# A change to a kernel

A Trainium2 kernel in Tile. Each change is traced through the code before it is run; then its result is given, and at the end why.

## The inputs

From the reference program:

~~~python
D_MODEL = 1024
BATCH = 1
SEQ = 1024
DEPTH = 1
GRID_W = 64
CTX_LEN = 256
N_MIXERS = 3
N_MOD = 6
NORM_EPS = 1e-6
FFN_HIDDEN = ((8 * D_MODEL + 3 * 256 - 1) // (3 * 256)) * 256
S5_GROUP_CH = 16
S5_GROUPS = D_MODEL // S5_GROUP_CH
S5_STATE = 64
SSD_D_INNER = 2 * D_MODEL
SSD_HEADDIM = 64
SSD_HEADS = SSD_D_INNER // SSD_HEADDIM
SSD_GROUPS = 8
SSD_HPG = SSD_HEADS // SSD_GROUPS
SSD_STATE = 128
SSD_CONV = 5
SSD_CHUNK = 128
SSD_BC_DIM = 2 * 2 * SSD_GROUPS * SSD_STATE
SSD_CONV_DIM = SSD_D_INNER + SSD_BC_DIM
SSD_IN_DIM = SSD_D_INNER + SSD_CONV_DIM + 2 * SSD_HEADS
NA_HEADS = 16
NA_HEAD_DIM = D_MODEL // NA_HEADS
NA_ROWS = 8
NA_COLS = 16
N_S5 = (DEPTH + N_MIXERS - 1) // N_MIXERS
N_SSD = (DEPTH + N_MIXERS - 2) // N_MIXERS
N_NA = (DEPTH + N_MIXERS - 3) // N_MIXERS
kernel_name = "hybrid_s5_ssd_natten_prefix_dit"
F32 = jnp.float32
~~~

The reference program's inputs, by name, type and shape:

~~~text
x: float32 [1, 1024, 1024]
c: float32 [1, 1024]
ctx: float32 [1, 256, 1024]
c_ctx: float32 [1024]
ada_w: float32 [1, 1024, 6144]
ada_b: float32 [1, 6144]
norm_mix: float32 [1, 1024]
norm_ffn: float32 [1, 1024]
norm_final: float32 [1024]
ffn_w1: float32 [1, 1024, 2816]
ffn_w3: float32 [1, 1024, 2816]
ffn_w2: float32 [1, 2816, 1024]
s5_lam_re: float32 [1, 2, 64, 64]
s5_lam_im: float32 [1, 2, 64, 64]
s5_log_step: float32 [1, 2, 64]
s5_b_re: float32 [1, 2, 64, 64, 16]
s5_b_im: float32 [1, 2, 64, 64, 16]
s5_c_re: float32 [1, 2, 64, 16, 64]
s5_c_im: float32 [1, 2, 64, 16, 64]
s5_d: float32 [1, 1024]
s5_w_glu: float32 [1, 1024, 1024]
s5_b_glu: float32 [1, 1024]
ssd_w_in: float32 [0, 1024, 8256]
ssd_conv_w: float32 [0, 5, 6144]
ssd_conv_b: float32 [0, 6144]
ssd_dt_bias: float32 [0, 2, 32]
ssd_a_log: float32 [0, 2, 32]
ssd_d: float32 [0, 32]
ssd_norm: float32 [0, 2048]
ssd_w_out: float32 [0, 2048, 1024]
na_w_qkv: float32 [0, 1024, 3072]
na_w_o: float32 [0, 1024, 1024]
na_rpb: float32 [0, 16, 15, 31]
~~~

## The kernel

This version passes the check below. Parts that the changes do not touch are left out, as marked.

~~~python
import math
from contextlib import ExitStack
from itertools import chain
import numpy as np
import concourse.bass as bass
import concourse.tile as tile
from concourse import mybir
F32 = mybir.dt.float32
R32 = mybir.dt.float32r
I32 = mybir.dt.int32
AF = mybir.ActivationFunctionType
OP = mybir.AluOpType
AX = mybir.AxisListType
P = 128
D = 1024
# ... lines 16 to 19 left out
T = 8
G = 64
HC = 16
# ... lines 23 to 27 left out
PROG1 = ("A22 B0 A26 C02 G1 A30 A34 C03 A40 K0 A44 A48 C10 K1 L2 A54 G2 C11 A60 F10 C12 F11 C13 T0 T1 T2 T3 A64 M0 M1 K2 R0 P0 Y0 Y1 K3 L3 R1 C20 P1 Y2 Y3 T4 T5 G3 T6 T7 C21 C22 C23 K4 R2 P2 Y4 Y5 K5 R3 P3 Y6 Y7 T8 T9 T10 T11 C30 C31 R4 P4 Y8 Y9 C32 C33 R5 P5 Y10 Y11 M2 m0 F30 F31")
PROG2 = ("k6 Z0 N0 Z1 Z2 D0 Z3 N1 k7 D1 Z4 H0 H1 K6 N2 D2 H2 K7 T12 T13 T14 T15 N3 Z5 D3 H3 N4 D4 z6 z7 I0 J0 I1 J1 w0 w1 l1 H4 N5 D5 I2 J2 H5 I3 J3 W0 W1 x0 x1 x2 x3"
         " Q6 H6 I4 J4 Q7 b0 I5 J5 H7 g03 g13 I6 J6 g23 g05 g15 I7 J7 V1 w20 w21 g26 x10 x11 x12 x13")
# ... lines 31 to 36 left out
def s5_ffn_kernel(tc, a, out):
    nc = tc.nc
    V, S, E, PE, SY = nc.vector, nc.scalar, nc.gpsimd, nc.tensor, nc.sync
    ctx = ExitStack()
    with ctx:
        ctx.enter_context(tc.manual_schedule())
        sb = ctx.enter_context(tc.tile_pool(name="sb", bufs=1))
        def region(tag, kb, dt=F32):
            return sb.tile([P, int(kb * 256)], dt, tag=tag, name=tag)
        def view(reg, kb, shape, parts=P):
            off = int(round(kb * 256))
            n = int(np.prod(shape))
            v = reg[:parts, off:off + n]
            if len(shape) > 1:
                names = "abcdef"[:len(shape)]
                v = v.rearrange(f"p ({' '.join(names)}) -> p {' '.join(names)}",
                                **{k: d for k, d in zip(names, shape)})
            return v
        ENG = {"S": S, "V": V, "E": E}
        R0 = region("r0", 7)
        RA = region("ra", 80.5)
        RU = region("ru", 40)
        RC = [region(f"c{i}", 16) for i in range(4)]
        RXa, RXc = region("rxa", 8), region("rxc", 8)
        RW = region("rw", 6)
        def bc(ap, axis, n):
            sh = list(ap.shape)
            sh.insert(axis, n)
            return ap.unsqueeze(axis).to_broadcast(sh)
        def tt(o, x, y, op, eng=V):
            eng.tensor_tensor(out=o, in0=x, in1=y, op=op)
        def stt(o, x, s, y, op0, op1, eng=V):
            eng.scalar_tensor_tensor(out=o, in0=x, scalar=s, in1=y, op0=op0, op1=op1)
        def ts(o, x, s1, op0, s2=None, op1=None, eng=V):
            if op1 is None:
                eng.tensor_scalar(out=o, in0=x, scalar1=s1, scalar2=None, op0=op0)
            else:
                eng.tensor_scalar(out=o, in0=x, scalar1=s1, scalar2=s2, op0=op0, op1=op1)
        MUL, ADD, SUB = OP.mult, OP.add, OP.subtract
        pos = [0.0]
        def small(shape, parts=P):
            v = view(R0, pos[0], shape, parts)
            pos[0] += int(np.prod(shape)) / 256
            assert pos[0] <= 7, pos[0]
            return v
        cpk = small([HC + 3 * P + HC + 4 + T + 16 + 8])
        ident, blk, sel = (cpk[:, HC + i * P:HC + (i + 1) * P] for i in range(3))
# ... lines 84 to 87 left out
        modb = small([6, T])[:, 0:2]
        nrm = small([2, T])
        S5 = int(round(pos[0] * 256))
        cols = small([2, 2, G])
        LS = small([2, 3, G])
        KD = small([2, 4, 2, HC])[:, 0]
        scs, sc3 = small([8, 2]), small([8, 3])
        rsb, mod2, epsc = small([P + 32]), small([2, T]), small([2])
        mcol = small([4, T])
        ssq, ss2, rt, rtt = small([T, 4]), small([T]), small([T]), small([T])
        frs = small([T])
# ... lines 99 to 105 stand in the diff
        psA = tc.tile_pool(name="psA", bufs=1, space=bass.MemoryType.PSUM, reuse_waits="tile")
        pA = psA.__enter__()
        def pool(name):
            p_ = tc.tile_pool(name=name, bufs=1, space=bass.MemoryType.PSUM, reuse_waits="tile")
            return p_, p_.__enter__()
        prow = pA.tile([P, 512], F32, tag="r3", name="prow")
        LTa = pA.tile([P, 512], F32, tag="r0", name="lta")
        LTb = pA.tile([P, 512], F32, tag="r1", name="ltb")
        lbt = pA.tile([P, 512], F32, tag="r4", name="lbt")
        V.memset(prow, 0.0)
        psW, pW = pool("psW")
        NW = [4]
        def pw(shape=(4, P)):
            return pW.tile([P] + list(shape), F32, tag="w", name="pw", bufs=NW[0])
        def pv2():
# ... lines 121 to 130 stand in the diff
        S.dma_start(modb, a["modb"])
        S.dma_start(nrm, a["nrm"])
        BXY = view(RC[0], 0, [2, 2, 2, 16, HC])
        SY.dma_start(BXY[:, 0], a["bxy"][:, 0])
        stage = [[view(r, kb, [2, 512]) for r, kb in ((RC[3], 0), (RC[3], 4), (RC[2], 0), (RC[2], 4), (RC[0], 8), (RC[0], 12),
                                                      (RA, 34), (RA, 38))],
                 [view(RA, 42 + 4 * i, [2, 512]) for i in range(8)]]
        adaw = a["ada_w"]
        def ada1_load(h):
            for k in range(8):
                SY.dma_start(stage[h][k], adaw[k * P:(k + 1) * P, 0:2048].rearrange("p (b n) -> p b n", b=2)[:, :, 512 * h:512 * h + 512])
        ada1_load(0)
        SY.dma_start(BXY[:, 1], a["bxy"][:, 1])
        ada1_load(1)
        def ps_(i):
            return (LTa, lbt)[i // 8][:, G * (i % 8):G * (i % 8) + G]
        def t_(i):
            return view(RA, 0.75 + 0.25 * i, [G])
        V.memset(epsc[:, 0:1], EPS)
        V.memset(epsc[:, 1:2], 1.0)
        S.activation(scs, sc2, AF.Silu)
# ... lines 152 to 171 stand in the diff
        lre, lim, lst = lamp[:, 0], lamp[:, 1], lamp[:, 2]
        k2, k1, p1, dt, k4, kp, pp, sp, cs, pr, lrep, limp, r2p, snp, ta_, tb_ = [ps_(i) for i in range(16)]
        k3, r1, pw2, be, al, rp, r2, u2, pw3, sn, q1, q2, tc_, td_ = [t_(i) for i in range(14)]
        E7 = [1 / 5040, 1 / 720, 1 / 120, 1 / 24, 1 / 6, 0.5, 1.0]
        V.tensor_copy(lrep, lre)
        V.tensor_copy(limp, lim)
        ts(k1, lst, LOG2E, MUL, MAGIC, ADD)
        tt(k2, lre, lrep, MUL)
        ts(k1, k1, MAGIC, SUB, -127.0, OP.max)
        tt(k3, lim, limp, MUL)
        ts(k1, k1, 127.0, OP.min)
        tt(k2, k2, k3, ADD)
        stt(r1, k1, -LN2H, lst, MUL, ADD)
        ts(pw2.bitcast(I32), k1, 127.0, ADD, 8388608.0, MUL)
        stt(r1, k1, -LN2L, r1, MUL, ADD)
        ts(p1, r1, E7[0], MUL)
        V.reciprocal(k2, k2)
# ... lines 189 to 195 left out
        ts(kp, al, LOG2E, MUL, MAGIC, ADD)
        ts(k4, be, 1 / (2 * math.pi), MUL, MAGIC, ADD)
        ts(kp, kp, MAGIC, SUB, -127.0, OP.max)
        ts(k4, k4, MAGIC, SUB)
        ts(kp, kp, 127.0, OP.min)
# ... lines 201 to 205 left out
        ts(pw3.bitcast(I32), kp, 127.0, ADD, 8388608.0, MUL)
        ts(r2p, r2, 0.5, MUL)
        ts(r2, r2, 0.5, MUL)
        ts(pp, rp, E7[0], MUL)
        tt(u2, r2, r2p, MUL)
        stt(pp, pp, E7[1], rp, ADD, MUL)
        ts(sp, u2, SC[6], MUL)
        ts(cs, u2, CC[7], MUL)
# ... lines 214 to 216 left out
            stt(cs, cs, CC[j + 1], u2, ADD, MUL)
        tt(pp, pp, pw3, MUL)
        stt(sn, sp, 1.0, r2, ADD, MUL)
        stt(cs, cs, CC[1], u2, ADD, MUL)
        V.tensor_copy(snp, sn)
        stt(pp, pw3, -1.0, pp, ADD, ADD)
        stt(q1, cs, 1.0, sn, ADD, MUL)
        stt(q2, sn, -2.0, snp, MUL, MUL)
# ... lines 225 to 241 stand in the diff
        tt(r1, ta_, tc_, ADD)
# ... lines 243 to 249 stand in the diff
            tt(a_, x, yr, MUL)
            tt(b_, x[:, :, ::-1], yi, MUL)
            tt(o[:, :, 0], a_[:, :, 0], b_[:, :, 0], SUB)
            tt(o[:, :, 1], a_[:, :, 1], b_[:, :, 1], ADD)
        def dup(pt, src):
            for d in range(2):
# ... lines 256 to 274 stand in the diff
            PE.matmul(pt, cid[:, d], CP[:, :, i] if d else CP[:, ::-1, i], start=True, stop=True)
# ... lines 276 to 283 stand in the diff
            m = x.shape[1]
            a_, b_ = (view(RA, kb, [m, 2, G]) for kb in (42, 43))
            yr, yi = (bc(bc(y[:, i], 1, 2), 1, m) for i in range(2))
            tt(a_, x, yr, MUL, E)
            tt(b_, x[:, :, ::-1], yi, MUL, E)
            tt(o[:, :, 0], a_[:, :, 0], b_[:, :, 0], SUB, E)
            tt(o[:, :, 1], a_[:, :, 1], b_[:, :, 1], ADD, E)
        LH = view(RXc, 0, [2, 3, G])
        SQ = [LS[:, 0], view(RXa, 7.25, [3, G]), LH[:, 0], LH[:, 1], LS[:, 1]]
        def power8():
            pt = pv2()[:, 0, 0:128].rearrange("p (r q d e) -> p r q d e", r=2, q=8, d=2)
            for gp in range(2):
                for d in range(2):
                    sl = slice(64 * d, 64 * d + 64)
                    PE.matmul(pt[64 * gp:64 * gp + 64, :, :, d], ident[:, sl],
                              PW[:, 7].rearrange("p r (q e t) -> p r q e t", q=8, t=2)[:, :, :, :, gp], start=True, stop=True)
            pt = pt.rearrange("p r q d e -> p r (q d e)")
            S.copy(SQ[0][:, 0::2], pt)
            S.activation(SQ[0][:, 1], pt[:, 1], AF.Copy, scale=-1.0)
            S.copy(LQ[0], SQ[0])
        def powers(*ps_):
            t2 = view(RXc, 3, [G])
# ... lines 306 to 316 left out
        def pw_full(n):
            pt = pv2()[:, 0].rearrange("p (t i d a) -> p t i d a", t=4, i=2, d=2)
            for gp in range(2):
                for d in range(2):
                    PE.matmul(pt[64 * gp:64 * gp + 64, :, :, d], ident[:, 64 * d:64 * d + 64], PW[:, 4 * n:4 * n + 4, :, gp::2],
                              start=True, stop=True)
            S.copy(PWF[:, 4 * n:4 * n + 4], pt)
# ... lines 324 to 326 left out
        BL1 = [view(RC[1], 4 * i, [8, T, HC]) for i in range(3)] + [view(RC[0], 8 + 4 * i, [8, T, HC]) for i in range(2)]
        BL2 = [view(r, kb, [8, T, HC]) for r, kb in ((RC[1], 12), (RXc, 4), (RC[3], 4))]
        Win = [view(RC[r], kb, [2, 4, P]) for r, kb in ((3, 0), (2, 0), (2, 4))]
        BB = view(RC[3], 8, [2, G, HC])
        def bls(hb):
            return BL1[hb % 5], BL2[hb % 3]
        def bl_make(hb, o2=None):
# ... lines 334 to 336 left out
            es = slice(64 * d + 8 * b, 64 * d + 8 * b + 8)
            for i in range(2):
                l_ = bc((LBP[hb][:, i] if hb in LBP else LB[:, i, :, es]).rearrange("p s g -> p g s"), 3, HC)
                tt(o2 if i and o2 is not None else bls(hb)[i], bc(BXY[:, b // 2 % 2, i, d, 8 * (b % 2):8 * (b % 2) + 8], 2, T), l_, MUL, E if hb in PMUL else V)
        LBP = {}
        def lb_psum(hb, eng=V):
            n, o = {0: (0, 0), 2: (0, 128), 4: (1, 384), 7: (0, 0), 9: (0, 128), 11: (1, 384), 12: (2, 384), 14: (0, 0),
                    15: (0, 128)}[hb]
            bank = (lbt, LTa, tq)[n]
            b, d = bd(hb)
            LBP[hb] = bank[:, o:o + 128].rearrange("p (i s g) -> p i s g", i=2, s=T)
            src = LB[:, :, :, 64 * d + 8 * b:64 * d + 8 * b + 8]
            if eng is S:
                S.copy(LBP[hb], src)
            else:
                eng.tensor_copy(LBP[hb], src)
# ... lines 353 to 357 left out
        def bl_tr(hb, copy=True):
# ... lines 359 to 361 left out
            for j in range(2):
                for i in range(4):
                    PE.transpose(pt[:, j, P * i:P * i + P], t1[:, 4 * j + i].rearrange("p s h -> p (s h)"), ident)
            if not copy:
                return pt, w_
            S.copy(w_.rearrange("p j i n -> p (j i n)"), pt.rearrange("p j n -> p (j n)"))
            bb_copy(hb)
        def bb_copy(hb):
            b, d = bd(hb)
            S.copy(BB[:, d, 8 * b:8 * b + 8], bls(hb)[0][:, :, 7 if d == 0 else 0])
        r4, mx = view(RA, 74, [4, P]), view(RA, 76, [2, 2, 32])
        def mix_rows():
            S.copy(r4, prow.rearrange("p (m n) -> p m n", m=4))
        def mix_turn():
            for m in range(4):
                PE.transpose(prow[:, P * m:P * m + P], r4[:, m], ident)
        def mix_scale(h):
            hs, pt = slice(4 * h, 4 * h + 4), prow.rearrange("p (m n) -> p m n", m=4)
            for r in range(2):
                tt(cb[:, r, :, hs], pt.rearrange("p m (b j q) -> p b j m q", b=2, j=2)[:, :, h, :, r], modb[:, 0:2, hs], ADD)
            stt(cb[:, :, 1, hs], cb[:, :, 1, hs], 1.0, bc(nrm[:, 0, hs], 1, 2), ADD, MUL)
            for r in range(2):
                tt(mx[:, r].rearrange("p b (j g) -> p b j g", g=T), bc(cb[:, r, :, hs], 3, T), bc(bc(msk, 1, 4), 1, 2), MUL)
        pcol = prow[:, 0:128].rearrange("p (r b g) -> p r b g", r=2, b=2)
        def mix_sel(h):
            PE.matmul(colp[:, :, 32 * h:32 * h + 32], sel, mx[:, 0], start=True, stop=True)
            PE.matmul(pcol, sel, mx, start=True, stop=True)
        def mix_cols(h, eng=V):
            o = cols[:, :, :, 32 * h:32 * h + 32]
            if eng is S:
                S.copy(o, pcol)
            else:
# ... lines 394 to 412 stand in the diff
        sx_ = [view(RA, STB * q + 2 * j, [512]) for q in range(2) for j in range(2)]
        stg = (stg + sl_ + (sx_ + stg[:4] + sl_) * 2 + (sx_ + stg[:4]) * 3)[:64]
        was = [max([j for j in range(i) if stg[j] is stg[i]], default=-1) for i in range(64)]
        ada_at = [0, 0]
        abr = view(RW, 4, [512], 8)
        SY.dma_start(abr, a["abr"])
        def ada_load(m):
            while ada_at[0] < min(64, m):
                i = ada_at[0]
                h, k, b = i // 32, i // 4 % 8, i % 4
                c0 = (2 + b) * D + 512 * h
                SY.dma_start(stg[i], adaw[k * P:(k + 1) * P, c0:c0 + 512])
                ada_at[0] += 1
        def ada(n):
            if ada_at[1] == 0:
                for b in range(4):
                    PE.matmul(pm[32 * b:32 * b + 2], ident[0:8, 2 * b:2 * b + 2], abr, start=True, stop=False, tile_position=(0, 32 * b))
            for i in range(ada_at[1], n):
                while ada_at[0] < 64 and was[ada_at[0]] < i:
                    ada_load(ada_at[0] + 1)
                h, k, b = i // 32, i // 4 % 8, i % 4
# ... lines 434 to 463 stand in the diff
        u_lat(1)
        u_ctx(1)
        bb_copy(0)
        bl_make(3)
        lb_psum(2)
        bl_make(2)
        bl_sum(2)
        bl_sum(3)
        SY.dma_start(BXY[:, 0], a["bxy"][:, 2])
        lb_psum(4)
        bl_make(4)
        bl_sum(4)
        bl_make(5)
        def sums(hb):
            b, d = bd(hb)
            for j in range(2):
                w, pv = Win[hb % 3][:, j], pv2()
# ... lines 481 to 488 stand in the diff
                if d == 0:
                    S.copy(st, pv)
                else:
                    S.copy(st[:, 159:31:-1], pv[:, 32:160])
                    S.copy(st[:, 31::-1], pv[:, 0:32])
        def rot_ops(dst, src, lq, e0, eng, tmps):
            n, ne = dst.shape[1], dst.shape[3]
            ta, tb = (t[:, :2 * n * ne].rearrange("p (s r e) -> p s r e", r=2, e=ne) for t in tmps)
            return [lambda: tt(ta, src, bc(bc(lq[:, 0, e0:e0 + ne], 1, 2), 1, n), MUL, eng),
                    lambda: tt(tb, src[:, :, ::-1], bc(lq[:, 1:3, e0:e0 + ne], 1, n), MUL, eng),
# ... lines 499 to 506 left out
        ptmp = [view(RXc, 2 + i, [256]) for i in range(2)]
# ... lines 508 to 526 left out
        def products(ta, tb, src, lq):
            lq = lq.rearrange("p r (q e) -> p q r e", q=4)
            tt(ta, src, bc(lq[:, :, 0], 2, 2), MUL)
            tt(tb, src[:, :, ::-1], lq[:, :, 1:3], MUL)
# ... lines 531 to 535 left out
        Cs = [view(RXc, kb, [2, 2, 2, 8, HC]) for kb in (4, 0)]
        def cs_load(q, eng=SY):
            eng.dma_start(Cs[q % 2], a["cxy"][:, q])
        def cs_sign(q):
            f = view(RXc, 4 - 4 * (q % 2), [1024])[:, 256:]
            S.activation(f, f, AF.Copy, scale=-1.0)
        MB = view(RXa, 0, [D])
        def cl_ops(q, part, ct, how):
            ri, d = divmod(part, 2)
            def prod(i, o, h=slice(0, 8), eng=E):
                tt(o, bc(Cs[q % 2][:, i, ri, d, h], 2, T),
                   bc(PWF[:, ::1 - 2 * d, i, d, 8 * q + h.start:8 * q + h.stop].rearrange("p t a -> p a t"), 3, HC), MUL, eng)
            def add():
                if how is PE:
                    for h in range(2):
                        hs, pc = slice(4 * h, 4 * h + 4), pw([512])
                        for i, src in enumerate((o, ct)):
                            PE.matmul(pc, ident, src[:, hs].rearrange("p g t h -> p (g t h)"), start=i == 0, stop=i == 1)
                        S.copy(o[:, hs].rearrange("p g t h -> p (g t h)"), pc)
                elif how is SY:
# ... lines 556 to 558 left out
            o = CL[q][:, ri, d]
# ... lines 560 to 572 left out
        ct_ = [view(r, kb, [8, T, HC]) for r, kb in ((RW, 0), (RC[3], 0), (RC[3], 4), (RA, STB))]
        cts = [[ct_[0], ct_[0], ct_[1], ct_[2]], [ct_[0], ct_[1], ct_[2], ct_[0]], [ct_[1], ct_[2], ct_[0], ct_[1]], [ct_[3], ct_[0]] * 2]
        CL0 = cl_ops(0, 0, cts[0][0], SY) + cl_ops(0, 1, cts[0][1], SY)
        CLAT = {12: 1, 13: 1, 14: 2}
        for hb in range(16):
            sums(hb)
            ada1(1, *ADA1.get(hb, ()))
# ... lines 580 to 586 left out
            if hb == 3:
                mix_turn()
            if hb == 4:
                mix_scale(1)
                mix_sel(1)
            if hb in RSL:
                rs_lat(RSL[hb])
            if hb == 4:
                mix_cols(1)
# ... lines 596 to 602 stand in the diff
                powers(1)
                SY.dma_start(BXY[:, 1], a["bxy"][:, 3])
            if hb in UACT:
                u_act(*UACT[hb])
            if hb in UCTX:
                u_ctx(UCTX[hb])
            if hb >= 1:
                pair(hb - 1, E if hb - 1 in PPAIR else V)
            if hb == 5:
# ... lines 612 to 618 left out
            if hb == 3:
                pw_mul(PW[:, 2:3], PW[:, 0:1], PW[:, 1])
                tt(KD.rearrange("p q g h -> p (q g) h"), bc(pat, 1, 8), bc(dcol, 2, HC), MUL, E)
            if hb == 4:
                pw_mul(PW[:, 4:6], PW[:, 0:2], PW[:, 3])
                pw_mul(PW[:, 6:7], PW[:, 2:3], PW[:, 3])
# ... lines 625 to 638 left out
        S.activation(pm, cpk[:, 0:1].to_broadcast([P, 512]), AF.Copy, scale=0.0)
# ... lines 640 to 646 left out
        sf = [LTa[:, 384:448], LTa[:, 448:512]]
        cs_load(1, S)
        def zeros(t):
            S.copy(t, cpk[:, 0:1].to_broadcast([P, 15 * HC]))
            return t
        kt = zeros(pA.tile([P, 15 * HC], F32, tag="r3", name="kt"))
        KX = [cpk[:, HC + P:HC + P + 15 * HC], cols.rearrange("p a b g -> p (a b g)")[:, 0:15 * HC]]
        KX += [view(RW, 4 + i, [15 * HC]) for i in range(2)]
        KQ = [view(RA, STB * (2 + i // 2) + 2 * (i % 2), [4, P]) for i in range(4)]
        KD_ = [dr.tile([P, 4, 15 * HC], F32, tag=f"kd{q}", name=f"kd{q}") for q in range(4)]
        BBn = [view(r, kb, [2, 2, 16, HC]) for r, kb in ((RC[3], 8), (RXa, 4))]
        def bb_turn(h):
            pts = []
            for ri in range(2):
                pt = pw([2, 16, HC])
                pts.append(pt)
                for gp in range(2):
                    ps = slice(64 * ri, 64 * ri + 64)
                    PE.matmul(pt[64 * gp:64 * gp + 64].rearrange("p d a h -> p (d a) h"), ident[ps, ps],
                              BB[ps, :, 32 * h + gp:32 * h + 32:2].rearrange("p d a h -> p d a h"), start=True, stop=True)
            return pts
        def bb_put(h, pts):
            for ri in range(2):
                S.copy(BBn[h][:, ri], pts[ri])
        def bb(q, d, ri, a_):
            return BBn[q // 2][:, ri, d, 8 * (q % 2) + a_]
        def k_mats(q, hq, kts):
            tiles = [(g_, 2 * gi + hq, kts[g_][32 * gi:32 * gi + HC], slice(64 * g_, 64 * g_ + 64), (64 * g_, 32 * gi))
                     for gi in range(4) for g_ in range(2)]
            for d, c0, c1, ts_ in ((1, 128, 240, slice(7, 0, -1)), (0, 0, 112, slice(6, None, -1))):
                for ri in range(2):
                    for g_, a_, kv, ps, tp in tiles:
                        PE.matmul(kv[:, c0:c1], bb(q, d, ri, a_)[ps], CL[q][ps, ri, d, a_, ts_], start=ri == 0, stop=ri == 1,
                                  tile_position=tp)
            for g_, a_, kv, ps, tp in tiles:
                l0 = 64 * g_ + HC * (tp[1] // 32)
                PE.matmul(kv[:, 112:128], ident[ps, l0:l0 + HC], KD[ps, q, hq], start=True, stop=False, tile_position=tp)
            for d in range(2):
                for ri in range(2):
                    for g_, a_, kv, ps, tp in tiles:
                        PE.matmul(kv[:, 112:128], bb(q, d, ri, a_)[ps], Cs[q % 2][ps, 0, ri, d, a_], start=False,
                                  stop=d + ri == 2, tile_position=tp)
            for g_ in range(2):
                gq, kx = 2 * hq + g_, KX[2 * hq + g_]
                S.copy(kx, kts[g_])
                S.dma_start(KD_[q][:, gq], kx)
        def toeplitz(u):
# ... lines 694 to 696 left out
            src = bass.AP(rows.tensor, rows.offset, [[HC, T], [n, 4 * HC], [1, P]])
            SY.dma_start(KQ[u % 4], src)
# ... lines 699 to 725 left out
        def fill(q, h, reg, kb):
            tmps = [view(reg, kb + i, [256]) for i in range(2)]
            st, c0 = STQ[q], 32 * h
            for e in (0, 8):
                rot(st[:, 32 + c0:63 + c0:2, :, e:e + 8], st[:, 31 + c0:62 + c0:2, :, e:e + 8], LS[:, 0], 16 * q + e, E, tmps)
        MBd = dr.tile([2, 2, 512], F32, tag="mbd", name="mbd")
        def mod_cols(part):
            r8 = view(RA, 0, [4, P])
            if part == 0:
                S.copy(r8, pm.rearrange("p (j n) -> p j n", j=4))
                for i in range(2):
                    SY.dma_start(MBd[i], r8[96 * i:96 * i + 2].rearrange("p j n -> p (j n)"))
            elif part == 1:
                pt = pw()
                for j in range(4):
                    PE.transpose(pt[:, j], r8[:, j], ident)
                for h in range(2):
                    S.copy(mcol[:, :, 4 * h:4 * h + 4].rearrange("p b j -> p j b"), pt[:, :, h:P:32])
            elif part == 2:
                E.tensor_copy(mod2[:, 0], mcol[:, 1])
                tt(mod2[:, 1], mcol[:, 2], epsc[:, 1:2].to_broadcast([P, T]), ADD, E)
                tt(mod2[:, 1], mod2[:, 1], nrm[:, 1], MUL, E)
        def mod_row(i):
            SY.dma_start(MB, MBd[i:i + 1].rearrange("o h n -> o (h n)").to_broadcast([P, D]))
        def turned(k, half, hs, eng):
# ... lines 751 to 753 left out
            src = STQ[k // 2][:, c1:c1 - n:-1, :, e:e + 4]
            if eng is S:
                S.copy(hs, src)
            else:
                eng.tensor_copy(hs, src)
        def flat(t):
            return t.rearrange("p t h -> p (t h)")
        def yview(k, gp):
            return Y[:, k].rearrange("p t (a e h) -> p e a t h", e=2, h=HC)[:, gp]
        def states_mm(k, pts, half, hs, start):
            for a_ in range(4):
                for ri in range(2):
                    for d in range(2):
                        cs_ = slice(64 * (half ^ d), 64 * (half ^ d) + 64)
                        c0 = 31 + 64 * half
                        for gp in range(2):
                            ps = slice(64 * gp, 64 * gp + 64)
                            st = hs[ps, :, ri, a_] if d else STQ[k // 2][ps, c0:c0 + 64, ri, 8 * (k % 2) + a_]
                            PE.matmul(flat(pts[gp][cs_, a_]), st, flat(CL[k // 2][ps, ri, d, 4 * (k % 2) + a_]),
                                      start=start and ri == 0, stop=ri == 1 and (start or a_ == 3))
        def states_all(k, pts, hs):
            for a_ in range(4):
                for ri in range(2):
                    for d in range(2):
                        for c in range(2):
                            cs_ = slice(64 * c, 64 * c + 64)
                            for gp in range(2):
                                ps = slice(64 * gp, 64 * gp + 64)
                                st = hs[ps, cs_, ri, a_] if d else STQ[k // 2][ps, 31 + 64 * c:95 + 64 * c, ri, 8 * (k % 2) + a_]
                                PE.matmul(flat(pts[gp][cs_, a_]), st, flat(CL[k // 2][ps, ri, d, 4 * (k % 2) + a_]),
                                          start=False, stop=a_ + ri + d == 5)
        def x_mm(k, pool):
            pts = [pool([4, T, HC]) for _ in range(2)]
            for a_ in range(4):
# ... lines 788 to 794 stand in the diff
        HSe = [view(r, kb, [64, 2, 4]) for r, kb in ((RC[3], 14), (RC[3], 12), (RC[3], 14), (RC[3], 12), (RA, 2), (RA, 0))]
        HSl = [view(RA, STB * (i // 3) + 4.125 + 2 * (i % 3), [64, 2, 4]) for i in range(6)]
        HSq = {6: view(RA, 0, [P, 2, 4]), 7: view(RA, STB, [P, 2, 4])}
        def run(prog):
            for w in prog.split():
                op, i = w[0], int(w[1:])
                if op == "A":
                    ada(i)
# ... lines 803 to 808 left out
                elif op == "K":
                    k_mats(*divmod(i, 2), KT.get(i) or [kt, zeros(pw([15 * HC])) if i < 4 else pm[:, 0:15 * HC]])
                elif op == "L":
                    cs_load(i, S)
                elif op == "G":
# ... lines 814 to 823 left out
                elif op == "T":
# ... lines 825 to 827 left out
                elif op == "Z":
# ... lines 829 to 831 left out
                elif op == "P":
                    inner[i] = x_mm(i, pw)
# ... lines 834 to 837 left out
                elif op == "Y":
                    S.copy(yview(i // 2, i % 2), inner[i // 2][i % 2])
                elif op == "N":
                    late[i] = [pe8([4, T, HC]) for _ in range(2)]
                    states_mm(i, late[i], 1, HSl[i], True)
                elif op == "D":
                    for gp, po in enumerate(late[i]):
                        tt(yview(i, gp), po, yview(i, gp), ADD)
                elif op == "H":
                    if i in late:
                        S.activation(Y[:, i], Y[:, i], AF.Gelu_apprx_tanh)
                    else:
                        for gp in range(2):
                            S.activation(yview(i, gp), inner[i][gp], AF.Gelu_apprx_tanh)
                elif op == "I":
                    if GH[0] is None:
                        GH[0] = tuple(view(region(t, 16, R32), 0, [4, 8, P]) for t in ("c1", "c0"))
# ... lines 855 to 857 left out
                elif op == "W":
# ... lines 859 to 861 left out
                    v = slice(1024 * i, 1024 * i + 1024)
                    split(wr0[i], (WR[0][0][:, v], WR[0][1][:, v]), E, V)
                elif op == "w":
                    cq, h = divmod(i, 10)
                    SY.dma_start(wr0[h], a["w_glu"][cq][:, 1024 * h:1024 * h + 1024])
                elif op == "b":
                    SY.dma_start(bglu, a["b_glu"].to_broadcast([P, D]))
# ... lines 869 to 872 left out
                elif op == "x":
                    gate(i % 10, slice(4 * (i // 10), 4 * (i // 10) + 4))
# ... lines 875 to 883 left out
        wr0 = [view(RXa, 4, [1024]), view(RW, 0, [1024])]
        bglu = view(RU, 32, [D])
        wraw = view(RXc, 0, [2048])
        def load_glu(cq):
            SY.dma_start(wraw, a["w_glu"][cq])
        def pe8(shape, tag="e", bufs=8):
            return pE.tile([P] + list(shape), F32, tag=tag, name="pe", bufs=bufs)
        def gt_hi(k, half, eng=S):
            pt = pe8([4, P])
            for i in range(4):
                PE.transpose(pt[:, i], Y[:, k, 4 * half + i], ident)
            if eng is S:
                S.copy(GH[half][0][:, :, k], pt)
# ... lines 897 to 904 left out
        def split(raw, hl, eng=V, ceng=S):
            if ceng is S:
                S.copy(hl[0], raw)
# ... lines 908 to 913 left out
        def gate(s, ks):
            y = Y[:, ks, s]
            n = y.shape[2] if len(y.shape) == 4 else 0
            g = MB.rearrange("p (k n) -> p k n", n=P)[:, ks]
            tt(y, y, bc(g, 2, n) if n else g, MUL, E)
        def glu_mm(cq, s, ks):
# ... lines 920 to 925 left out
            for k in ks[n:]:
                PE.matmul(pz, h_[:, k], wH[:, k], start=n == 0, stop=False)
                PE.matmul(pz, h_[:, k], wL[:, k], start=False, stop=False)
                PE.matmul(pz, l_[:, k], wH[:, k], start=False, stop=n == 7)
# ... lines 930 to 932 left out
        HOW = [[{"P": PE, "Y": SY, "E": E, "V": V}[c] for c in h] for h in HOWS.split()]
# ... lines 934 to 941 left out
        xs = [view(X1, 4 * i, [D]) for i in range(4)]
        for s in range(4):
            SY.dma_start(xs[s], xr[:, s])
        TT = [[view(GR, 32 + 16 * i + 8 * j, [4, 4, P]) for j in range(2)] for i in range(3)]
        def glu_unit(cq, s, *others):
# ... lines 947 to 949 left out
            cs_ = slice(cq * 256, cq * 256 + 256)
# ... lines 951 to 960 left out
            S.activation(o, y, AF.Square, accum_out=ssq[:, s, cq:cq + 1])
# ... lines 962 to 968 left out
        def rsqrt(o, x, t):
            ts(x, x, 1.0 / D, MUL, EPS, ADD)
            ts(o.bitcast(I32), x.bitcast(I32), 1, OP.logical_shift_right, 0x7fffffff, OP.bitwise_xor)
            ts(o, o, 0.68 * 2.0 ** -65, MUL)
# ... lines 973 to 976 left out
        def rms_steps(s0, s1):
            sl = slice(s0, s1)
            yield
            V.tensor_reduce(ss2[:, sl], ssq[:, sl], AX.X, ADD)
            rsqrt(rt[:, sl], ss2[:, sl], rtt[:, sl])
            yield
        def h2s(s, tbs, kk, eng=V):
            if eng is V:
                ts(tbs[kk], Y[:, 4 * kk:4 * kk + 4, s], rt[:, s:s + 1], MUL)
            else:
                tt(tbs[kk], Y[:, 4 * kk:4 * kk + 4, s], bc(rt[:, s:s + 1].to_broadcast([P, P]), 1, 4), MUL, eng)
# ... lines 988 to 992 left out
        def h2t_steps(s, pool, tbs, kk):
            h_, l_ = gh_(s)
            pt, tb, ks = pool([4, P]), tbs[kk], slice(4 * kk, 4 * kk + 4)
            for i in range(4):
                PE.transpose(pt[:, i], tb[:, i], ident)
# ... lines 998 to 1000 left out
            for i in range(4):
                k = 4 * kk + i
                if kk:
                    ts(tb[:, i], pt[:, i], mod2[:, 1, k:k + 1], MUL, mod2[:, 0, k:k + 1], ADD)
                else:
                    S.activation(tb[:, i], pt[:, i], AF.Identity, bias=mod2[:, 0, k:k + 1], scale=mod2[:, 1, k:k + 1])
            yield
            S.copy(h_[:, ks], tb)
# ... lines 1009 to 1016 left out
        def raw13(ft, a0=0, a1=4):
            SY.dma_start(wraw[:, 512 * a0:512 * a1], a["w13"][ft].rearrange("p w k n -> p (w k n)")[:, 512 * a0:512 * a1])
        tba = [[view(RXa, 4 * j + 2 * i, [4, P]) for i in range(2)] for j in range(2)]
        load_glu(3)
        for cq in range(4):
            for s in range(4):
                k = 4 * cq + s
                glu_unit(cq, s, *([gt_steps(k)] if cq < 2 else []))
                if cq < 2 and s % 2:
                    gate(slice(4, 8), slice(k - 1, k + 1))
                if cq == 0 and s in (1, 2):
                    v = slice(1024 * s - 1024, 1024 * s)
# ... lines 1029 to 1032 left out
                if cq == 3:
                    SY.dma_start(xs[s], xr[:, s + 4])
# ... lines 1035 to 1039 left out
        def t_split(o, x, eng):
            S.copy(o[0], x)
# ... lines 1042 to 1211 left out
        NFb = view(RXc, 0, [8, P])
        junk2 = view(RXc, 4, [2, 4, P])
        xn = [view(r, kb + 2 * i, [4, P]) for r, kb in ((RU, 32), (RXa, 4)) for i in range(2)]
        def fin_rms(s):
            r = frs[:, s:s + 1]
            tt(r, ssq[:, s, 0:1], ssq[:, s, 1:2], ADD)
            S.activation(r, r, AF.Sqrt, bias=epsc[:, 0:1], scale=1.0 / D)
        def fin_out(s, n):
            r, ks = frs[:, s:s + 1], slice(4 * n, 4 * n + 4)
            o = Y[:, ks, s]
            if n:
                V.reciprocal(r, r)
                stt(o, o, r, NFb[:, ks], MUL, MUL)
            else:
                o = xn[s % 4]
                S.activation(o, o, AF.Copy, scale=r)
            SY.dma_start(out.rearrange("(c s) (k n) -> c s k n", s=T, n=P)[:, s, ks], o)
# ... lines 1229 to 1264 left out
        for f in list(PAIRS) + [NFT - 2]:
            U = [("U", f, j) for j in range(7)]
            if f == NPL:
                seq += U
            else:
                M = {j: ("D", f - 2, j) for j in range(2, 7)}
                seq += U[:3] + [M[6], M[2], M[5], M[3], U[3], M[4]] + U[4:]
            if f in PAIRS:
                U = [("U", f + 1, j) for j in range(7)]
                n = 4 if f == NPL else 1
                seq += U[:n] + [("D", f, 1)] + U[n:n + 2] + [("D", f, 7)] + U[n + 2:]
        seq += [("U", NFT - 1, j) for j in range(7)]
        def produce(i):
# ... lines 1278 to 1281 left out
            if kind == "D":
# ... lines 1283 to 1311 left out
        UN = [sum(x[0] == "U" for x in seq[:i]) for i in range(len(seq))]
# ... lines 1313 to 1321 left out
        def d_mm(i):
# ... lines 1323 to 1325 left out
            for s, pd in d_banks(i, j):
                cs_ = slice(s * P, s * P + P)
                for n, (w, b) in enumerate(((gh, wh), (gh, wl), (gl, wh))):
                    PE.matmul(pd, w[:, cs_], b, start=j in (1, 2, 4) and n == 0, stop=n == 2,
# ... lines 1330 to 1345 left out
        def hi(o, x):
            S.copy(o[0], x)
        def lo(o, x, eng=V):
            tt(o[1], x, o[0].bitcast(F32), SUB, eng)
        def post_u(i, ft, j):
            pu, plain, f = u_bank(i), ft >= NFT - 2, ft % 2 == 0
            if j == 0:
                S.copy(t0, pu)
# ... lines 1354 to 1360 left out
            elif j == 4:
# ... lines 1362 to 1365 left out
                else:
# ... lines 1367 to 1369 left out
                    S.copy(rA if f else rC, pu)
            elif j == 5:
                tt(t0, pu, t0, ADD)
            else:
# ... lines 1374 to 1379 left out
                elif f:
                    tt(pu, t0, pu, MUL)
                    tt(rA, rA, pu, SUB)
                    S.copy(rB, pu)
# ... lines 1384 to 1422 left out
        for i, (kind, ft, j) in enumerate(seq):
            if i:
                (u_mm if kind == "U" else d_mm)(i)
            produce(i + 4)
            if kind == "D":
# ... lines 1428 to 1435 left out
            if kind == "U":
# ... lines 1437 to 1443 left out
        SY.dma_start(NFb.rearrange("p k n -> p (k n)"), a["norm_final"].to_broadcast([P, D]))
        down([NFT - 2, NFT - 1], True)
        psF.__exit__(None, None, None)
_SHAPE = (1, SEQ, D)
def layouts(i):
# ... lines 1449 to 1452 left out
    blk = np.kron(np.eye(8, dtype=np.float32), np.ones((HC, HC), np.float32))
# ... lines 1454 to 1459 left out
    cc = np.stack([f["c"].reshape(8, P), f["c_ctx"].reshape(8, P)]).transpose(2, 1, 0).reshape(P, 16)
    dd = f["s5_d"].reshape(4, 4, 2, 2, HC).transpose(3, 1, 4, 0, 2).reshape(P, 8)
    a["cpk"] = c(np.concatenate([np.zeros((P, HC), np.float32), ident, blk, sel, pat, sg, msk, cc, dd], 1))
    a["modb"] = c(f["ada_b"].reshape(6, 8, P)[:2].transpose(2, 0, 1))
    a["abr"] = c(f["ada_b"].reshape(6, 2, 512)[2:].reshape(8, 512))
    a["nrm"] = c(np.stack([f["norm_mix"].reshape(8, P), f["norm_ffn"].reshape(8, P)]).transpose(2, 0, 1))
    tr = lambda t: t[0].reshape(2, G, NS).transpose(0, 2, 1).reshape(P, G)
    ls = np.broadcast_to(f["s5_log_step"][0].reshape(2, 1, G), (2, NS, G)).reshape(P, G)
    a["lam"] = c(np.stack([tr(f["s5_lam_re"]), tr(f["s5_lam_im"]), ls], 1))
    br, bi = (f[n][0].reshape(P, NS, HC).transpose(1, 0, 2) for n in ("s5_b_re", "s5_b_im"))
    bxy = np.stack([np.concatenate([br, bi]), np.concatenate([bi, br])], 1).reshape(P, 2, 2, 4, 16, HC)
    a["bxy"] = c(bxy.transpose(0, 3, 1, 2, 4, 5))
    cr, ci = (f[n][0].transpose(3, 0, 1, 2).reshape(NS, 2, 4, 8, 2, HC).transpose(4, 0, 2, 1, 3, 5) for n in ("s5_c_re", "s5_c_im"))
# ... lines 1473 to 1479 stand in the diff
    a["b_glu"] = c(f["s5_b_glu"])
    w = np.stack([f["ffn_w1"][0], f["ffn_w3"][0]]).reshape(2, 8, P, NFT, P)
    a["w13"] = c(w.transpose(3, 2, 0, 1, 4))
    a["w2"] = c(f["ffn_w2"][0])
    a["norm_final"] = c(f["norm_final"].reshape(1, D))
    return a
def kernel(**inputs):
    import concourse.bacc as bacc
    from concourse.bass_utils import run_bass_kernel_spmd
    nc = bacc.Bacc("TRN2", target_bir_lowering=False, num_devices=1, dynamic_dma_scratch_size=8192)
    arrays, aps = {}, {}
    for name, v in layouts(inputs).items():
        arrays[f"in_{name}"] = v
        aps[name] = nc.dram_tensor(f"in_{name}", v.shape, mybir.dt.from_np(v.dtype), kind="ExternalInput").ap()
    out = nc.dram_tensor("out_0", (SEQ, D), F32, kind="ExternalOutput").ap()
# ... lines 1495 to 1497 left out
    return r.results[0]["out_0"].reshape(_SHAPE)
~~~

## The check

Each version is built for the chip and then run in the instruction-level simulator with its race detector on. The run must end, and the outputs must be finite and agree with the reference within bounds. A version can fail by a data race, a semaphore race, a deadlock, NaN or inf, wrong values, a read of memory that it has not written, or a refusal by the build. The simulator fills memory that was never written with NaN and refuses most reads of bytes that still belong to an earlier tile. Tile gives a tile its slot at its first write; tiles of one tag take their slots in the order in which the code first writes them, while other ready work may be reordered; a deadlock over slots is found when the kernel is built.

## Change 1, to the kernel above

~~~diff
--- before.py
+++ after.py
@@ -99,7 +99,7 @@
         STB = 20.125
         STQ = [view(RA, STB * q + 0.125, [160, 2, 16]) for q in range(4)]
         STE = view(RA, 0, [4, 161, 2, 16]).rearrange("p q c r e -> p c q r e")[:, 1:]
-        U = view(RU, 0, [G, 160])
+        U = view(RU, 0, [8, 5, 8, 32])
         Y = view(RU, 0, [8, T, P])
         CL = [view(r, 0, [2, 2, 8, T, HC]) for r in RC]
         dr = ctx.enter_context(tc.tile_pool(name="dram", bufs=1, space=bass.MemoryType.DRAM))
@@ -121,10 +121,11 @@
             return pW.tile([P, 2, 512], F32, tag="v", name="pv", bufs=2)
         lamp = view(RA, 0, [3, G])
         SY.dma_start(lamp, a["lam"])
-        X, Xc = U[:, :, 32:160], U[:, :, 0:32]
+        def xu(b, n0=0, n1=8):
+            return U[:, b, 1:5, n0:n1]
         xr = a["x"].rearrange("(c s) d -> c s d", s=T)
         for h in range(4):
-            SY.dma_start(X[:, 16 * h:16 * h + 16], a["xT"][:, 16 * h:16 * h + 16])
+            SY.dma_start(U[:, 2 * h:2 * h + 2, 1:5], a["xT"][h])
         ctxT = view(RXa, 0, [G, 32])
         SY.dma_start(ctxT, a["ctxT"])
         S.dma_start(cpk, a["cpk"])
@@ -152,20 +153,28 @@
         V.memset(sc3, 0.0)
         V.tensor_copy(sc3[:, :, 1], scs[:, :, 0])
         junk = [view(RC[1 + 2 * (i // 4)], 4 * (i % 4) + 8 * (i // 4), [2, 512]) for i in range(6)]
-        psx, psc = pw([4, P]), pw([16, 32])
+        psx, psc = pw([P]), pw([4, 32])
         def ada1(h, *ks):
             for k in ks:
                 for b in range(2):
                     i = 2 * b + h
                     PE.matmul(prow[32 * i:32 * i + 2], scs[:, k], stage[h][k][:, b], start=k == 0, stop=k == 7, tile_position=(0, 32 * i))
+        def row_sums(i, po):
+            for n in range(4):
+                PE.matmul(po, blk, junk[i % 6][:, 0, P * n:P * n + P], start=i % 8 == 0 and n == 0, stop=i in (7, 9) and n == 3)
         for i in range(10):
-            src = X[:, 8 * i:8 * i + 8] if i < 8 else ctxT[:, 32 * i - 256:32 * i - 224]
-            jk, po = junk[i % 6], psx if i < 8 else psc
-            S.activation(jk.rearrange("p a b -> p (a b)").rearrange("p (g c) -> p g c", c=src.shape[2]), src, AF.Square)
+            jk = junk[i % 6]
+            if i < 8:
+                S.activation(jk.rearrange("p a (g k c) -> p k (a g) c", k=4, c=32), xu(i), AF.Square)
+            else:
+                S.activation(jk.rearrange("p a n -> p (a n)"), ctxT[:, 32 * i - 256:32 * i - 224].rearrange("p g c -> p (g c)"), AF.Square)
             tt(jk[:, 0], jk[:, 0], jk[:, 1], ADD, E)
-            PE.matmul(po.rearrange("p g c -> p (g c)"), blk, jk[:, 0], start=i % 8 == 0, stop=i in (7, 9))
-            if i == 8:
-                ada1(0, 0)
+            if i < 8:
+                row_sums(i, psx)
+            else:
+                ada1(0, 2 * i - 16)
+                row_sums(i, psc.rearrange("p g c -> p (g c)"))
+                ada1(0, 2 * i - 15)
         rsx, rsc = rsb[:, 0:P], rsb[:, P:P + 32]
         cid = view(RA, 13.5, [2, P])
         E.tensor_copy(cid.rearrange("p d (j n) -> p d j n", j=2), bc(ident.rearrange("p (d n) -> p d n", d=2), 2, 2))
@@ -225,17 +234,18 @@
         ts(q1, q1, 2.0, MUL)
         PWF = view(RXa, 0, [T, 2, 2, 32])
         PW = view(RA, 76.5, [8, 2, G])
-        CP = view(RA, 5.5, [T, 2, G])
+        Z = view(RA, 5.5, [2 * T, 2, G])
+        CP, P1 = Z[:, 0::2], Z[:, 3]
         yb = LTb[:, 0:128].rearrange("p (r n) -> p r n", r=2)
         rsp, rcp, colp = LTb[:, 256:384], LTb[:, 128:160], LTb[:, 384:512].rearrange("p (b g) -> p b g", b=2)
         cb = LTb[:, 192:224].rearrange("p (r b j) -> p r b j", r=2, b=2)
         LQ = [t.rearrange("p (r e) -> p r e", e=G) for t in (LTa[:, 0:192], LTa[:, 192:384])]
-        qi = PW[:, 0, 1]
+        qi = P1[:, 1]
         stt(pr, q2, 1.0, pp, ADD, MUL)
         stt(qi, pp, 1.0, q1, ADD, MUL)
         tt(pr, pr, q2, ADD)
         tt(ta_, qi, limp, MUL)
-        ts(PW[:, 0, 0], pr, 1.0, ADD)
+        ts(P1[:, 0], pr, 1.0, ADD)
         tt(tc_, pr, lre, MUL)
         tt(tb_, qi, lrep, MUL)
         tt(td_, pr, lim, MUL)
@@ -243,7 +253,7 @@
         tt(q1, tb_, td_, SUB)
         tt(CP[:, 0, 0], r1, k2, MUL)
         tt(CP[:, 0, 1], q1, k2, MUL)
-        def cmul(o, x, tmps=(LTa, view(RXc, 0, [256]))):
+        def cmul(o, x, tmps=(LTa, view(RXc, 0, [512]))):
             m = x.shape[1]
             a_, b_ = (t[:, :128 * m].rearrange("p (m r n) -> p m r n", m=m, r=2) for t in tmps)
             yr, yi = (bc(bc(yb[:, i], 1, 2), 1, m) for i in range(2))
@@ -256,19 +266,14 @@
                 sl = slice(64 * d, 64 * d + 64)
                 for j in range(2):
                     PE.matmul(pt[64 * j:64 * j + 64, :, sl], ident[:, sl], src(d), start=True, stop=True)
-        V.tensor_copy(yb, PW[:, 0])
-        cmul(PW[:, 1:2], PW[:, 0:1])
-        cmul(CP[:, 1:2], CP[:, 0:1])
-        V.tensor_copy(yb, PW[:, 1])
-        cmul(PW[:, 3:4], PW[:, 1:2])
-        cmul(CP[:, 2:4], CP[:, 0:2])
-        V.tensor_copy(yb, PW[:, 3])
-        cmul(CP[:, 4:6], CP[:, 0:2])
-        cmul(CP[:, 6:8], CP[:, 2:4])
-        ada1(0, 1, 2)
-        V.tensor_reduce(rsx, psx.rearrange("p g c -> p c g"), AX.X, ADD)
-        V.tensor_reduce(rsc, psc.rearrange("p g c -> p c g"), AX.X, ADD)
-        S.activation(rsb, rsb, AF.Sqrt, bias=epsc[:, 0:1], scale=1.0 / D)
+        S.activation(rsx, psx, AF.Sqrt, bias=epsc[:, 0:1], scale=1.0 / D)
+        V.tensor_copy(yb, P1)
+        cmul(Z[:, 2:0:-1], Z[:, 0:4:3])
+        V.tensor_copy(yb, Z[:, 1])
+        cmul(Z[:, 4:7], Z[:, 0:3])
+        V.tensor_copy(yb, Z[:, 5])
+        cmul(CP[:, 4:8], CP[:, 0:4])
+        ada1(0, 4)
         LB = view(RC[2], 8, [2, T, P])
         def lb_dup(d, i, pt):
             pt = pt.rearrange("p (s g) -> p s g", s=T)
@@ -276,8 +281,10 @@
             S.activation(LB[:, i, :, G * d:G * d + G], pt, AF.Copy, scale=sgn[:, 0:1] if i else 1.0)
         for i in range(2):
             lb_dup(0, i, pw([512]))
-        cmul(PW[:, 7:8], PW[:, 3:4])
-        ada1(0, *range(3, 8))
+        V.reciprocal(rsp, rsx)
+        V.tensor_reduce(rsc, psc.rearrange("p g c -> p c g"), AX.X, ADD)
+        S.activation(rsc, rsc, AF.Sqrt, bias=epsc[:, 0:1], scale=1.0 / D)
+        ada1(0, *range(5, 8))
         psW.__exit__(None, None, None)
         psW, pW = pool("psV")
         def pw_mul(o, x, y):
@@ -394,19 +401,20 @@
                 eng.tensor_copy(o, pcol)
         def u_ctx(b):
             gs = slice(8 * b, 8 * b + 8)
-            tt(Xc[:, gs], Xc[:, gs], bc(cols[:, 1, 1, gs], 2, 32), MUL, E)
-            tt(Xc[:, gs], Xc[:, gs], bc(cols[:, 1, 0, gs], 2, 32), ADD, E)
+            tt(U[:, b, 0], U[:, b, 0], bc(cols[:, 1, 1, gs], 2, 32), MUL, E)
+            tt(U[:, b, 0], U[:, b, 0], bc(cols[:, 1, 0, gs], 2, 32), ADD, E)
         def rs_lat(b):
             if b < 8:
-                gs = slice(8 * b, 8 * b + 8)
-                tt(X[:, gs], X[:, gs], bc(rsp, 1, 8), MUL)
+                tt(xu(b), xu(b), bc(rsp.rearrange("p (k c) -> p k c", k=4), 2, 8), MUL)
         def u_act(b, n0, n1):
-            for g in range(8 * b + n0, 8 * b + n1):
-                S.activation(X[:, g], X[:, g], AF.Identity, bias=cols[:, 0, 0, g:g + 1], scale=cols[:, 0, 1, g:g + 1])
+            for n in range(n0, n1):
+                g, x = 8 * b + n, U[:, b, 1:5, n]
+                S.activation(x, x, AF.Identity, bias=cols[:, 0, 0, g:g + 1], scale=cols[:, 0, 1, g:g + 1])
         def u_lat(b, n0=0):
             gs = slice(8 * b + n0, 8 * b + 8)
-            tt(X[:, gs], X[:, gs], bc(colp[:, 1, gs], 2, P), MUL)
-            tt(X[:, gs], X[:, gs], bc(colp[:, 0, gs], 2, P), ADD)
+            x = xu(b, n0)
+            tt(x, x, bc(bc(colp[:, 1, gs], 2, 32), 1, 4), MUL)
+            tt(x, x, bc(bc(colp[:, 0, gs], 2, 32), 1, 4), ADD)
         stg = [view(r, kb + 2 * i, [512]) for r, kb, n in ((RC[2], 8, 4), (RC[1], 4, 6), (RC[3], 4, 2), (RC[0], 8, 4), (RC[1], 0, 2))
                for i in range(n)]
         sl_ = [view(RC[2], 2 * i, [512]) for i in range(4)]
@@ -434,30 +442,34 @@
                 PE.matmul(pm[32 * b:32 * b + 2], sc3[:, k, 1 - h:3 - h], stg[i], start=False, stop=i >= 60, tile_position=(0, 32 * b))
                 ada_at[1] += 1
         tq = None
-        V.reciprocal(rsp, rsx)
         rs_lat(0)
+        V.reciprocal(rcp, rsc)
+        def ctx_rows(b0, b1):
+            tt(U[:, b0:b1, 0], ctxT[:, 8 * b0:8 * b1].rearrange("p (b g) c -> p b g c", g=8), bc(bc(rcp, 1, 8), 1, b1 - b0), MUL)
+        ctx_rows(0, 2)
         bl_make(1)
         bl_sum(1)
         lb_psum(0, S)
         pr0 = pv2()
         o2 = pr0.rearrange("p j (i s h) -> p (j i) s h", i=4, s=T)
         bl_make(0, o2)
-        tt(BL1[0], BL1[0], o2, ADD)
-        V.reciprocal(rcp, rsc)
-        tt(Xc[:, 0:16], ctxT[:, 0:16], bc(rcp, 1, 16), MUL)
         mix_rows()
         pl1 = pv2()
-        lb_dup(1, 0, pl1[:, 0])
         mix_turn()
         mix_scale(0)
+        tt(BL1[0], BL1[0], o2, ADD)
+        lb_dup(1, 0, pl1[:, 0])
+        mix_sel(0)
         pt, w_ = bl_tr(0, copy=False)
-        mix_sel(0)
         S.copy(w_[:, 0].rearrange("p i n -> p (i n)"), pt[:, 0])
         mix_cols(0, S)
         V.tensor_copy(w_[:, 1].rearrange("p i n -> p (i n)"), pt[:, 1])
         u_act(0, 0, 4)
         u_lat(0, 4)
         u_ctx(0)
+        cmul(Z[:, 15:16], Z[:, 5:6])
+        for i, j in ((0, 3), (1, 1), (3, 5), (7, 15)):
+            S.copy(PW[:, i], Z[:, j])
         lb_dup(1, 1, pl1[:, 1])
         rs_lat(1)
         bl_tr(1)
@@ -481,8 +493,8 @@
                 for ri in range(2):
                     for i in range(4):
                         c0 = 160 * (i // 2)
-                        PE.matmul(pv[64 * (i % 2):64 * (i % 2) + 64, ri, c0:c0 + 160], w[:, i, 64 * ri:64 * ri + 64],
-                                  U[:, 8 * b + 4 * j + i], start=True, stop=True)
+                        PE.matmul(pv[64 * (i % 2):64 * (i % 2) + 64, ri, c0:c0 + 160].rearrange("p (k c) -> p k c", k=5), w[:, i, 64 * ri:64 * ri + 64],
+                                  U[:, b, :, 4 * j + i], start=True, stop=True)
                 pv = pv[:, :, 0:320].rearrange("p r (e c) -> p c r e", e=2)
                 e = 8 * (b % 2) + 4 * d + 2 * j
                 st = STQ[b // 2][:, :, :, e:e + 2]
@@ -596,7 +608,7 @@
                 tq = pA.tile([P, 512], F32, tag="r3", name="tq")
                 LQ += [t[:, o_:o_ + 192].rearrange("p (r e) -> p r e", e=G) for t, o_ in ((tq, 0), (tq, 192), (LTb, 256))]
             if hb == 0:
-                tt(Xc[:, 16:], ctxT[:, 16:], bc(rcp, 1, G - 16), MUL)
+                ctx_rows(2, 8)
             if hb == 1:
                 powers(0)
             if hb == 2:
@@ -788,7 +800,7 @@
                 for gp in range(2):
                     g = 2 * a_ + gp
                     kq = KQ[(2 * k + g // 4) % 4][:, g % 4].rearrange("p (t h) -> p t h", t=T)[:, ::-1]
-                    PE.matmul(pts[gp][:, a_], U[:, 8 * k + g, 32:160], kq, start=a_ == 0, stop=False)
+                    PE.matmul(pts[gp][:, a_], U[:, k, 1:5, g], kq, start=a_ == 0, stop=False)
             return pts
         scan()
         inner = {}
@@ -1473,7 +1485,7 @@
     cxy = np.stack([np.stack([cr, ci], 3), np.stack([ci, cr], 3)], 3)
     a["cxy"] = c(cxy.reshape(P, 4, 2, 2, 2, 8, HC))
     a["x"] = c(f["x"][0])
-    a["xT"] = c(f["x"].reshape(P, T, G, HC).transpose(1, 3, 2, 0).reshape(P, G, P))
+    a["xT"] = c(f["x"].reshape(4, 32, T, 4, 2, 8, HC).transpose(3, 2, 6, 4, 0, 5, 1).reshape(4, P, 2, 4, 8, 32))
     a["ctxT"] = c(f["ctx"].reshape(32, T, G, HC).transpose(1, 3, 2, 0).reshape(P, G, 32))
     a["ada_w"] = c(f["ada_w"][0])
     a["w_glu"] = c(f["s5_w_glu"][0].reshape(8, P, 4, 256).transpose(2, 1, 0, 3).reshape(4, P, 2048))
~~~

### Trace

**Step 1, the hunks.**
- H1: `U` becomes [8,5,8,32] in RU.
- H2: `X`/`Xc` are replaced by `xu(b)`, and x loads from `xT[h]`.
- H3: `psx`/`psc` shrink to [P]/[4,32] in tag w. `row_sums` does four accumulating matmuls per unit. `ada1(0,0..3)` are interleaved.
- H4: `Z` is [16,2,64] at RA 5.5, with CP = even rows and P1 = `Z[:,3]`.
- H5: the cmul temporary in RXc grows to 512 elements.
- H6: the power products are redone, and Sqrt reads `psx` directly.
- H7: `rsp`, `rsc` and `ada1(0,5..7)` move.
- H8: `u_ctx`, `rs_lat`, `u_act`, `u_lat` take the new layout.
- H9: the pre-loop order changes, with `ctx_rows`, a late `cmul` and copies into PW.
- H10: `sums` rhs/out. H11: `ctx_rows(2,8)`. H12: `x_mm` stationary operand. H13: `xT` host layout.

**Step 2, U size and load.** 8·5·8·32 = 10240 elements = 40 KiB, the size of RU. The host splits seq into (k4, c32, T) and channels into (h4, b2, n8, HC). `transpose(3,2,6,4,0,5,1)` gives h, T, HC, b, k, n, c. Reshaped, [P,2,4,8,32] has partition (T HC), as `ctxT` and `blk` expect. The target `U[:, 2h:2h+2, 1:5]` has that shape; h=0 fills blocks 0-1 and h=3 fills blocks 6-7. Slot k=0 is left for ctx, filled by `ctx_rows`.

**Step 3, squares.** The output of "p a (g k c) -> p k (a g) c" has g = 4. Steps a=512 and g=128 merge into 8 at step 128, so the shape is [P,4,8,32], equal to `xu(i)`. Element (a,g,k,c) holds x² of n = 4a+g. After `tt(jk[:,0], jk[:,0], jk[:,1])`, four runs of 128 remain, each ordered (k c). `row_sums` adds the four runs into `psx`, and i=0..7 gives 64 groups. Start is at i=0,n=0 and stop at i=7,n=3. For ctx, i=8 covers groups 0..31. The halves sum to 16 groups, the four runs leave [4,32], and start holds at i=8,n=0 (8%8==0). The later reduce over g takes the 4. `psx` and `psc` are separate tiles, hence separate banks, so one group's start cannot clear the other's bits.

**Step 4, ada1 coverage.** i=8 issues k=0 then 1, and i=9 issues k=2 then 3. Then come `ada1(0,4)` and 5,6,7. Each k appears once, start at 0, stop at 7, on prow quadrants 0 and 2. Does anything overwrite `stage[0]` first? Junk lies in RC[1] and RC[3] 8..16. LB is RC[2] 8..16. Stages are RC[3] 0..8, RC[2] 0..8, RC[0] 8..16 and RA 34..42. Nothing overlaps.

**Step 5, Z extent.** 16·2·64 = 2048 elements = 8 KiB, so Z spans RA 5.5..13.5. `cid` starts at 13.5. `t_` ends at 4.25 and `lamp` at 0.75. STQ[0] covers Z, but the first `sums` comes after the last Z read, which is `lb_dup(1,1)`. The lines left out near here cannot be inspected.

**Step 6, power algebra.** yb=P.
- `Z[:, 2:0:-1]` is rows 2,1 and `Z[:, 0:4:3]` is rows 0,3: Z2 = C·P = CP1, Z1 = P².
- yb=P²: Z4 = CP2, Z5 = P⁴, Z6 = Z2·P² = CP3.
- yb=Z5: CP4..7 = rows 8,10,12,14 from rows 0,2,4,6.

All correct, and no output row is also an input row.

The temporaries at m=4 use all 512 LTa columns. Are `ps_` values 0..7 still needed? `k2` is last read by `CP[:,0,1]` and `pp` by `qi`, both earlier on VectorE. LQ is filled later. The SBUF temporary is RXc 0..2, and BL2 starts at 4. Each tensor_tensor has one PSUM input (`yb`, then `a_`), so the two-PSUM-input rule of the Trainium skill's PSUM page is kept.

**Step 7, late cmul.** `cmul(Z[:,15:16], Z[:,5:6])` needs yb = P⁴ still in LTb 0:128. Printed writers of LTb in between touch `rcp` 128:160, `cb` 192:224, `rsp` 256:384 and `colp` 384:512. `mix_sel` starts a matmul group in this bank. By the PSUM page a start clears bits and not data, so yb survives. The LTa 0:128 scratch is free, because `lb_psum(0,S)` uses lbt. The body of `bl_sum` is left out.

Copies (0,3),(1,1),(3,5),(7,15) give P, P², P⁴, P⁸ in PW 0,1,3,7. The first printed consumers of PW are defined for the hb loop: `power8`, and `pw_mul`, which fills 2 at hb 3, then 4..6 at hb 4. PW is therefore written in time.

**Step 8, norms.** The `rsx` Sqrt reads `psx` after its last matmul, and `rsp` is its reciprocal. `rsc` is reduced and square-rooted before psW exits; `rcp` later reads only SBUF `rsc`. Tag w holds psx, psc and two `lb_dup` tiles: four of NW=4.

**Step 9, consumers.** `rs_lat`: rsp → [P,4,32] → [P,4,8,32], matching `xu` with columns (k c). `u_lat(0,4)`: colp [P,4] → [P,4,32] → [P,4,4,32], matching. `u_act` is [P,4,32] with the right g. `u_ctx` on GpSimd uses SBUF `cols`. `ctx_rows(0,2)` is [P,2,8,32] everywhere, (2,8) is [P,6,8,32], and `rcp` is written just above. None has more than three free dimensions, as many as `bl_make` already has.

**Step 10, order and slots in H9.** Tag v has two slots: pr0, pl1, then the tile in `bl_tr(0)`. The third needs pr0's last reader, `tt(BL1[0], BL1[0], o2, ADD)`, which is now after `mix_scale(0)` but before `bl_tr(0)`. Can that add wait in a circle? It follows `mix_scale` on VectorE, which needs `mix_turn`, which needs `mix_rows`; none of them needs the third tile. `lb_dup(1,0)` writes pl1, which already fits. `bl_tr(0)` still sees the summed BL1[0]. `mix_sel` overwrites prow 0:128 after `mix_scale` has read it.

**Step 11, matmuls.** In `sums`, `U[:, b, :, 4j+i]` is [P,5,32]. The output split k=5 puts ctx in 0:32 and latents in 32:160, the order `st` uses. In `x_mm`, the stationary operand `U[:, k, 1:5, g]` is [P,4,32] at steps 256 and 1, 128 columns in order (k c). Is a two-level stationary pattern legal? The SBUF page describes operands as up to 4-D step/count patterns, and the tensor page gives a 3-D weight pattern for DoubleRow. The pattern is encodable; a builder-side shape check is not visible.

**Step 12, U against Y.** U block k spans elements 1280k..1280k+1280, and Y[k] spans 1024k..1024k+1024. Y[k] never reaches U[k+1], and `P` precedes its `Y`. k=1: Y 1024..2048, U[2] from 2560. k=7: Y ends at 8192. Safe.

**Step 13, weighing.** No fault was found in layout, algebra, slots or lifetimes. The riskiest new access is the late read of `yb` with Z15, closed by the disjoint LTb slices in `rsp, rcp, colp`. The remaining doubt is the multi-dimensional stationary operand and the unseen lines. The forecast is that the version passes.

Verdict before the run: it passes the check (chance of passing: 85 in 100).

### Result

The version was refused by the build.

~~~text
AssertionError: matmul: the stationary operand (lhsT) lowers to [[10240, 128], [256, 4], [1, 32]], which must be a [K, M] pattern with exactly one free dimension (got 3 dims including the partition dim); slice or rearrange lhsT so its free dims merge (the compiler back end: "RHS AP can only have one free dimension")
  line 1508, in kernel: s5_ffn_kernel(tc, aps, out)
  line 946, in s5_ffn_kernel: run(PROG1)
  line 845, in run: inner[i] = x_mm(i, pw)
  line 803, in x_mm: PE.matmul(pts[gp][:, a_], U[:, k, 1:5, g], kq, start=a_ == 0, stop=False)
~~~

## Trying a fix

The build refuses the stationary operand `U[:, k, 1:5, g]` in `x_mm`, which step 11 left as a doubt. `U` is now [8, 5, 8, 32], so one latent block steps by 8·32 = 256 elements and holds 32 contiguous columns: `[256, 4], [1, 32]` behind the partition pair `[10240, 128]`. The two free dimensions cannot merge, as 256 is not 32. The old `U[:, 8 * k + g, 32:160]` was one run of 128; the x_mm line of the change set the fault off. A repair must present one free dimension and keep position 32n+c in output partition 32n+c. Four matmuls, one per block, do that without a staging copy or another layout. In `sums`, the only other printed matmul on `U` uses it as the moving operand, and the build passed it.

~~~diff
--- before.py
+++ after.py
@@ -801,5 +801,7 @@
                     g = 2 * a_ + gp
                     kq = KQ[(2 * k + g // 4) % 4][:, g % 4].rearrange("p (t h) -> p t h", t=T)[:, ::-1]
-                    PE.matmul(pts[gp][:, a_], U[:, k, 1:5, g], kq, start=a_ == 0, stop=False)
+                    for n in range(4):
+                        PE.matmul(pts[gp][32 * n:32 * n + 32, a_], U[:, k, 1 + n, g], kq, start=a_ == 0, stop=False,
+                                  tile_position=(0, 32 * n))
             return pts
         scan()
~~~

Each stationary operand is now [128, 32] at step 1. Outputs start at partitions 0, 32, 64 and 96, with column tiles placed as `ada1` places its own. At `a_ == 0` each quadrant gets its own start, and later columns find clear bits, so the four starts together do what one did. No space is added; x_mm issues 32 matmuls for 8. The risk is a fault later in the build or in the run that the refusal hid. Chance of passing: 82 in 100.

The patched version passed the check.

The run confirms that one free dimension per stationary operand satisfies the build, and that no second fault was hidden for this check; the patched version was not run on a chip. The patch cures the fault for the check, adds no wait and keeps the whole change. It gives up the single matmul per output column block: each call of `x_mm` now issues 32. The explicit `tile_position` was not tested alone.

## Why change 1 failed

The deciding rule comes from the build: the stationary operand of a plain matmul such as this one has a partition dimension and exactly one free dimension, so axes that stay separate after slicing are refused even when they name the right 128 columns. Before the change, `U[:, 8 * k + g, 32:160]` met it, because the latent positions of a group lay in one run. By the Trainium skill's PSUM page a start clears bits only in the quadrants that it writes, so the split needs its start on each of the four.

On a chip. The build refuses this version, so no program exists and nothing reaches a chip.

The trace in hindsight. Step 11 reached the right operand and asked the right question, "Is a two-level stationary pattern legal?", but answered it with "The pattern is encodable". Its support was the general 4-D operand layout and the 3-D weight pattern. The Trainium skill's TensorE page gives the latter as a constraint of fp8 DoubleRow, while this is a plain fp32 matmul. What an engine operand can encode was taken for what the stationary operand may be.

The step computed the steps 256 and 1 itself; with runs of 32 they cannot merge, so the operand kept two free dimensions. Step 13 named the operand as a remaining doubt, yet called the late read of `yb` the riskiest access and left the forecast at a pass.

The counts of steps 4, 5 and 8 hold on recount: junk and stage regions are disjoint, `Z` ends at 13.5, and tag w holds four tiles.

To carry over. When a relayout splits the column axis of a tensor used as a matmul's stationary operand, lower that slice to step and count pairs and check that its free dimensions merge into one. A multi-level pattern allowed for another mode or operand does not settle it.
